# A change to a kernel

A Trainium2 kernel in raw Bass. Each change is traced through the code before it is run; then its result is given, and at the end why.

## The inputs

From the reference program:

~~~python
D_MODEL = 1024
BATCH = 1
SEQ = 256
DEPTH = 2
CHUNK = 64
N_A_LAYERS = DEPTH // 2
N_B_LAYERS = DEPTH - N_A_LAYERS
M_HEADS = 4
M_QK_DIM = D_MODEL // (2 * M_HEADS)
M_V_DIM = D_MODEL // M_HEADS
M_QK_WIDTH = M_HEADS * M_QK_DIM
M_V_WIDTH = M_HEADS * M_V_DIM
M_IN_WIDTH = 2 * M_QK_WIDTH + 2 * M_V_WIDTH + 2 * M_HEADS
GATE_SOFTCAP = 15.0
MH_NORM_EPS = 1e-6
A_HEADS = 16
A_KV_HEADS = 4
A_HEAD_DIM = D_MODEL // A_HEADS
A_GROUP = A_HEADS // A_KV_HEADS
A_KV_WIDTH = A_KV_HEADS * A_HEAD_DIM
WINDOW = 128
WINDOW_CHUNKS = WINDOW // CHUNK
ROPE_THETA = 10000.0
N_EXPERTS = 16
N_GROUPS = 4
EXPERTS_PER_GROUP = N_EXPERTS // N_GROUPS
TOP_K = 2
D_FF_EXPERT = D_MODEL // 2
DN_ALPHA = (2.0 * DEPTH) ** 0.25
DN_BETA = (8.0 * DEPTH) ** -0.25
LN_EPS = 1e-5
kernel_name = 'yoco_mlstm_swa_sink_grouped_moe_deepnorm'
~~~

The reference program's inputs, by name, type and shape:

~~~text
x: float32 [1, 256, 1024]
w_in_a: float32 [1, 1024, 3080]
b_gates_a: float32 [1, 8]
mh_norm_a: float32 [1, 1024]
w_out_a: float32 [1, 1024, 1024]
w_kv_shared: float32 [1024, 512]
w_q_b: float32 [1, 1024, 1024]
sinks_b: float32 [1, 16]
w_out_b: float32 [1, 1024, 1024]
w_router: float32 [1024, 16]
b_router: float32 [16]
w_gu: float32 [2, 16, 1024, 1024]
w_down: float32 [2, 16, 512, 1024]
ln_g: float32 [2, 2, 1024]
ln_b: float32 [2, 2, 1024]
~~~

## The kernel

This version passes the check below. Parts that the changes do not touch are left out, as marked.

~~~python
import concourse.bass as bass
from concourse import mybir
from contextlib import ExitStack
F32 = mybir.dt.float32
I32 = mybir.dt.int32
ACT = mybir.ActivationFunctionType
ALU = mybir.AluOpType
AX_X = mybir.AxisListType.X
SEQ, D = 256, 1024
P = 128
NT = SEQ // P
KC = D // P
HALF = 512
M_HEADS, M_V = 4, 256
M_QK = 128
QK_W, V_W = M_HEADS * M_QK, M_HEADS * M_V
A_HEADS, A_KV, DH, CHUNK = 16, 4, 64, 64
PAIRS = A_HEADS // 2
KV_W = A_KV * DH
EXPERTS, GROUPS, FF = 16, 4, 512
PER_GROUP = EXPERTS // GROUPS
FC = FF // P
SLOTS = 64
USED = 64
START = 1
U = 4
TURNS = EXPERTS // U
ALPHA = 4.0 ** 0.25
CAP = 15.0
LN_EPS, MH_EPS = 1e-5, 1e-6
LOW = -1.0e30
NG, ND = 4, 2
G_MIX = [0, 20]
G_EXP = [4, 22]
D_EXP = [0, 17]
D_KV = 16
def build(nc, x, w_in_a, b_gates_a, mh_norm_a, w_out_a, w_kv_shared, w_q_b, sinks_b, w_out_b,
          w_router, b_router, w_gu, w_down, ln_g, ln_b, rope, out):
    ctx = ExitStack()
    with ctx:
        def sb(name, shape, dt=F32):
            return ctx.enter_context(nc.sbuf_tensor(name, shape, dt))
        def sem(name):
            return ctx.enter_context(nc.semaphore(name))
        big = [sb(f"big{n}", [P, KC, D]) for n in range(NG)]
        small = [sb(f"small{n}", [P, FC, D]) for n in range(ND)]
        ident = sb("ident", [P, P])
        tri = sb("tri", [P, P])
        ones = sb("ones", [P, 1])
        zero = sb("zero", [P, 1])
        slot_no = sb("slot_no", [P, SLOTS])
        rank16 = sb("rank16", [P, EXPERTS])
        rank4 = rank16[:, EXPERTS - GROUPS:EXPERTS]
        rows = sb("rows", [9, D])
        h = sb("h", [P, NT, D])
        hT = sb("hT", [P, KC, SEQ])
        bufA = sb("bufA", [P, 2048])
        bufB = sb("bufB", [P, 2048])
        bufC = sb("bufC", [P, 1536])
        v_shift = sb("v_shift", [P, NT, KV_W])
        w_gate = sb("w_gate", [P, KC, 2 * M_HEADS])
        w_rt = sb("w_rt", [P, KC, EXPERTS])
        b_rt = sb("b_rt", [P, EXPERTS])
        sink = sb("sink", [P, A_HEADS])
        b_gate = sb("b_gate", [M_HEADS, 2])
        cs = sb("cs", [P, NT, DH])
        st = sb("st", [P, 160])
        qkT = bufA[:, :].rearrange("p (g n) -> p g n", g=8)
        gate_o = bufA[:, :].rearrange("p (t n) -> p t n", t=NT)
        val = bufB[:, :].rearrange("p (t n) -> p t n", t=NT)
        wts = bufC[:, :].rearrange("p (h n) -> p h n", h=M_HEADS)
        lane = [bufC[0:M_HEADS, n * SEQ:(n + 1) * SEQ] for n in range(6)]
        kdup = bufB[:, 0:1024].rearrange("p (t g d n) -> p t g d n", t=NT, g=A_KV, d=2)
        q_rot = gate_o
        qT = bufB[:, :].rearrange("p (j n) -> p j n", j=PAIRS)
        kT = bufC[:, 0:1024].rearrange("p (g n) -> p g n", g=A_KV)
        v_tok = bufC[:, 1024:1536].rearrange("p (t n) -> p t n", t=NT)
        prob = [bufA[:, n * 512:(n + 1) * 512] for n in range(2)]
        probT = [bufA[:, 1024 + n * 512:1024 + (n + 1) * 512] for n in range(2)]
        res = gate_o
        xe = [bufB[:, n * 512:(n + 1) * 512].rearrange("p (k s) -> p k s", k=KC) for n in range(2)]
        ye = [bufB[:, 1024 + n * 512:1024 + (n + 1) * 512] for n in range(2)]
        pick = [bufC[:, n * 128:(n + 1) * 128].rearrange("p (t s) -> p t s", t=NT) for n in range(2)]
        pickg = [bufC[:, 256 + n * 256:256 + (n + 1) * 256].rearrange("p (t d s) -> p t d s", t=NT, d=2)
                 for n in range(2)]
        act_g = [bufC[:, 768 + n * 256:768 + (n + 1) * 256] for n in range(2)]
        back = [v_shift[:, n, :] for n in range(2)]
        heT = bufC[:, 1280:1536]
        spill_w = hT[:, 0:4, :].rearrange("p k n -> p (k n)")
        r_logit = st[:, 0:32]
        r_prob = st[:, 32:64].rearrange("p (t e) -> p t e", t=NT)
        r_sel = st[:, 64:96].rearrange("p (t e) -> p t e", t=NT)
        r_a = st[:, 96:128].rearrange("p (t e) -> p t e", t=NT)
        r_s = st[:, 128:160]
        ro = bufC[:, 1280:1376].rearrange("p (a n) -> p a n", a=3)
        oh1 = ro[:, 0, :].rearrange("p (t e) -> p t e", t=NT)
        oh2 = ro[:, 1, :].rearrange("p (t e) -> p t e", t=NT)
        oh = ro[:, 2, :].rearrange("p (t e) -> p t e", t=NT)
        pos = sb("pos", [P, EXPERTS, NT])
        gate = sb("gate", [P, EXPERTS, NT])
        extra_f = sb("extra_f", [P, 4])
        extra = sb("extra", [P, 1], I32)
        ln = st[:, 0:40].rearrange("p (t n) -> p t n", t=NT)
        pb = [ctx.enter_context(nc.psum_tensor(f"pb{n}", [P, HALF], F32)) for n in range(8)]
        big_in = [[sem(f"big_in{n}_{q}") for q in range(4)] for n in range(NG)]
        small_in = [[sem(f"small_in{n}_{q}") for q in range(2)] for n in range(ND)]
        big_used, small_used = sem("big_used"), sem("small_used")
        x_in, gates_w_in, params_in = sem("x_in"), sem("gates_w_in"), sem("params_in")
        consts = sem("consts")
        turned = sem("turned")
        hT_dve, hT_act = sem("hT_dve"), sem("hT_act")
        qk_done, qk_sb = sem("qk_done"), sem("qk_sb")
        gates_done, gates_read = sem("gates_done"), sem("gates_read")
        v_done, v_sb = sem("v_done"), sem("v_sb")
        lanes_ready = sem("lanes_ready")
        small_T, small_sb = sem("small_T"), sem("small_sb")
        m_bcast, s_done = sem("m_bcast"), sem("s_done")
        w_arg, w_exp, w_masked, p_ready = sem("w_arg"), sem("w_exp"), sem("w_masked"), sem("p_ready")
        o_done, o_sb, mh_bcast = sem("o_done"), sem("o_sb"), sem("mh_bcast")
        den_done, den_inv = sem("den_done"), sem("den_inv")
        num_done, sq_done, hn_ready = sem("num_done"), sem("sq_done"), sem("hn_ready")
        a2d, d2a = sem("a2d"), sem("d2a")
        mix_done = sem("mix_done")
        ln_rows, ln_std_in, ln_std, ln_scale, ln_norm, ln_ready = (
            sem("ln_rows"), sem("ln_std_in"), sem("ln_std"), sem("ln_scale"), sem("ln_norm"), sem("ln_ready"))
        logits, rt_exp_in, rt_exp, chosen, placed, lists = (
            sem("logits"), sem("rt_exp_in"), sem("rt_exp"), sem("chosen"), sem("placed"), sem("lists"))
        pick_ready, pickg_ready = sem("pick_ready"), sem("pickg_ready")
        x_got, x_sb = sem("x_got"), sem("x_sb")
        gu_done, silu_done, he_ready = sem("gu_done"), sem("silu_done"), sem("he_ready")
        heT_done, heT_sb, back_sb = sem("heT_done"), sem("heT_sb"), sem("back_sb")
        y_done, y_sb, sent = sem("y_done"), sem("y_sb"), sem("sent")
        ov = [{n: sem(f"ov{l}_{n}") for n in ("w_in", "w_used", "pick", "x", "xs", "gu", "silu", "he", "t",
                                               "ts", "y", "ys", "z", "zs", "dve")} for l in range(2)]
        res_ready = sem("res_ready")
        kv_done, v_split, k_rot, q_done, q_rotd, kT_done, kT_sb, qT_done, qT_sb, q_moved = (
            sem("kv_done"), sem("v_split"), sem("k_rot"), sem("q_done"), sem("q_rotd"), sem("kT_done"),
            sem("kT_sb"), sem("qT_done"), sem("qT_sb"), sem("q_moved"))
        sc_done, mx_ready, e_done, es_done, pn_ready, pT_done, pT_sb, pv_done, outT_sb = (
            sem("sc_done"), sem("mx_ready"), sem("e_done"), sem("es_done"), sem("pn_ready"), sem("pT_done"),
            sem("pT_sb"), sem("pv_done"), sem("outT_sb"))
        shift_zero = sem("shift_zero")
        dch, ach = sem("dch"), sem("ach")
        stored = sem("stored")
        block = ctx.enter_context(nc.Block())
        def big_at(n):
            return big[n % NG], big_in[n % NG], n // NG + 1
        def small_at(n):
            return small[n % ND], small_in[n % ND], n // ND + 1
        SCB = [[[2, 3], [4, 5]], [[0, 1], [6, 7]]]
        SC_ORDER = [(t, par, jj) for t in range(NT) for jj in range(2) for par in range(2)]
        @block.sync
        def _(sp):
            def load_big(n, src, wait=None):
                buf, sems, _ = big_at(n)
                sp.wait_ge(big_used, n + 1 if wait is None else wait)
                v = src.rearrange("(k p) n -> p k n", p=P)
                for q in range(4):
                    sp.dma_start(buf[:, 2 * q:2 * q + 2, :], v[:, 2 * q:2 * q + 2, :]).then_inc(sems[q], 16)
            def load_small(n, src, wait=None):
                buf, sems, _ = small_at(n)
                sp.wait_ge(small_used, n + 1 if wait is None else wait)
                v = src.rearrange("(k p) n -> p k n", p=P)
                for q in range(2):
                    sp.dma_start(buf[:, 2 * q:2 * q + 2, :], v[:, 2 * q:2 * q + 2, :]).then_inc(sems[q], 16)
            w_in = w_in_a[0]
            for q in range(4):
                sp.dma_start(big[0][:, :, q * 256:(q + 1) * 256],
                             w_in[:, q * 256:(q + 1) * 256].rearrange("(k p) n -> p k n", p=P)
                             ).then_inc(big_in[0][q], 16)
            load_big(1, w_in[:, 1024:2048])
            load_big(2, w_in[:, 2048:3072])
            load_big(3, w_out_a[0])
            for l in range(2):
                G0, D0 = G_EXP[l], D_EXP[l]
                if l == 1:
                    sp.wait_ge(small_used, D_KV + 1)
                    v = w_kv_shared.rearrange("(k p) n -> p k n", p=P)
                    buf, sems, _ = small_at(D_KV)
                    bv = buf[:, :, :].rearrange("p a (b n) -> p (a b) n", b=2)
                    for q in range(2):
                        sp.dma_start(bv[:, 4 * q:4 * q + 4, :], v[:, 4 * q:4 * q + 4, :]).then_inc(sems[q], 16)
                    load_big(G_MIX[1] + 1, w_out_b[0])
                for e in range(2):
                    load_big(G0 + e, w_gu[l, e])
                with sp.Fori(0, TURNS - 1) as i:
                    for u in range(U):
                        n = D0 + u
                        load_small(n, w_down[l, bass.ds(i * U + u, 1)].rearrange("a k n -> (a k) n"), i * U + (n + 1))
                        m = G0 + u + 2
                        load_big(m, w_gu[l, bass.ds(i * U + (u + 2), 1)].rearrange("a k n -> (a k) n"),
                                 i * U + (m + 1))
                for e in range(EXPERTS - U, EXPERTS):
                    load_small(D0 + e, w_down[l, e])
                    m = e + 2
                    if m < EXPERTS:
                        load_big(G0 + m, w_gu[l, m])
                    elif m == EXPERTS and l == 0:
                        load_big(G_MIX[1], w_q_b[0])
                s = ov[l]
                sp.wait_ge(lists, l + 1)
                sp.wait_ge(res_ready, 4 * (l + 1))
                rounds = sp.value_load(extra[0:1, 0:1], min_val=0, max_val=3)
                with sp.If(rounds > 0):
                    with sp.Fori(0, rounds) as j:
                        with sp.Fori(0, EXPERTS) as e:
                            n0 = (j * EXPERTS + e) * (KC + FC)
                            for k in range(KC + FC):
                                sp.wait_ge(s["w_used"], n0 + (k + START))
                                src = (w_gu[l, bass.ds(e, 1), k * P:(k + 1) * P, :] if k < KC else
                                       w_down[l, bass.ds(e, 1), (k - KC) * P:(k - KC + 1) * P, :])
                                sp.dma_start(spill_w, src.rearrange("a p n -> (a p) n")).then_inc(s["w_in"], 16)
            for t in range(NT):
                sp.wait_ge(ln_ready, 3 * NT + t + 1)
                sp.dma_start(out[0, t * P:(t + 1) * P, :], h[:, t, :]).then_inc(stored, 16)
            sp.wait_ge(stored, 16 * NT)
        @block.gpsimd
        def _(pool):
            nc.gpsimd.memset(ones[:, :], 1.0).then_inc(consts, 1)
            nc.gpsimd.memset(ident[:, :], 0.0).then_inc(consts, 1)
            nc.gpsimd.memset(zero[:, :], 0.0).then_inc(consts, 1)
            pool.wait_ge(consts, 3)
            nc.gpsimd.affine_select(out=ident[:, :], in_=ident[:, :], compare_op=ALU.not_equal, fill=1.0, base=0,
                                    pattern=[[-1, P]], channel_multiplier=1).then_inc(consts, 1)
            nc.gpsimd.affine_select(out=tri[:, :], in_=ones[:, 0:1].to_broadcast([P, P]), compare_op=ALU.is_ge, fill=0.0, base=0,
                                    pattern=[[1, P]], channel_multiplier=-1).then_inc(consts, 1)
            nc.gpsimd.iota(slot_no[:, :], pattern=[[1, SLOTS]], base=0, channel_multiplier=0,
                           allow_small_or_imprecise_dtypes=True).then_inc(consts, 1)
            nc.gpsimd.iota(rank16[:, :], pattern=[[-1, EXPERTS]], base=EXPERTS, channel_multiplier=0,
                           allow_small_or_imprecise_dtypes=True).then_inc(consts, 1)
            if USED < SLOTS:
                pool.wait_ge(consts, 7)
                nc.gpsimd.memset(slot_no[:, USED:SLOTS], -1.0e6).then_inc(consts, 1)
            for hd in range(M_HEADS):
                pool.wait_ge(w_exp, hd + 1)
# ... lines 236 to 238 left out
        NCONST = 7 + (USED < SLOTS)
        @block.tensor
        def _(pe):
            mm = nc.tensor.matmul
            def wait_big(n, q, i=0):
                _, sems, fill = big_at(n)
                pe.wait_ge(sems[q], i * 16 + 16 * fill)
            def turn(src, n):
                if n:
                    pe.wait_ge(hT_dve, 2 * n)
                    pe.wait_ge(hT_act, 2 * n)
                for b in range(4):
                    for kk in range(2):
                        for t in range(NT):
                            c = (2 * kk + t) * P
                            k = 2 * b + kk
                            last = nc.tensor.transpose(pb[4 + b][:, c:c + P], src[:, t, k * P:(k + 1) * P], ident[:, :])
                    last.then_inc(turned, 1)
            def wait_hT(n):
                pe.wait_ge(hT_dve, 2 * n)
                pe.wait_ge(hT_act, 2 * n)
# ... lines 260 to 272 left out
            def bcast_row(bank, row, c):
                return mm(pb[bank][:, :], ident[0:9, row:row + 1].to_broadcast([9, P]),
                          rows[:, c * HALF:(c + 1) * HALF], start=True, stop=True)
            def ln_bcast(l, which, g0, b0):
                r = 2 * l + which
                for c in range(2):
                    bcast_row(g0 + c, r, c)
                    last = bcast_row(b0 + c, 4 + r, c)
                last.then_inc(ln_rows, 1)
            pe.sem_inc(big_used, NG)
            pe.sem_inc(small_used, ND)
            for first in (x_got, gu_done, heT_done, y_done, sent, ov[0]["w_used"], ov[1]["w_used"]):
                pe.sem_inc(first, START)
            pe.wait_ge(x_in, 16)
            pe.wait_ge(consts, NCONST)
# ... lines 288 to 305 left out
            def v_bank_free(t, c):
                if (t, c) == (1, 1):
                    pe.wait_ge(gates_read, 2)
# ... lines 309 to 329 left out
            def o_bank_free(t, c):
                n = 2 * t + c
                if n == 1:
                    pe.wait_ge(small_sb, 1)
                if n >= 2:
                    pe.wait_ge(w_arg, 4 * (n - 1))
# ... lines 336 to 366 left out
            def moe(l):
# ... lines 368 to 370 left out
                for t in range(NT):
                    for k in range(KC):
                        last = mm(pb[0][:, t * EXPERTS:(t + 1) * EXPERTS], hT[:, k, t * P:(t + 1) * P],
                                  w_rt[:, k, :], start=k == 0, stop=k == KC - 1)
                last.then_inc(logits, 1)
# ... lines 376 to 384 left out
                with pe.Fori(0, TURNS) as i:
                    E0 = EXPERTS * l + i * U + START
                    def gather(u):
                        pe.wait_ge(pick_ready, E0 + (u + 1))
                        pe.wait_ge(x_sb, E0 + u)
                        for k in range(KC):
                            for t in range(NT):
                                last = mm(pb[1][:, k * SLOTS:(k + 1) * SLOTS], h[:, t, k * P:(k + 1) * P],
                                          pick[u % 2][:, t, :], start=t == 0, stop=t == NT - 1)
                        last.then_inc(x_got, 1)
# ... lines 395 to 408 left out
                    def scatter(u):
                        pe.wait_ge(y_sb, E0 + (u + 1))
                        pe.wait_ge(back_sb, E0 + (u + 1))
                        for t in range(NT):
                            for c in range(2):
                                last = mm(pb[4 + 2 * t + c][:, :], back[u % 2][c * 64:(c + 1) * 64, t * P:(t + 1) * P],
                                          ye[u % 2][c * 64:(c + 1) * 64, :], start=False, stop=False,
                                          skip_group_check=True)
                        last.then_inc(sent, 1)
# ... lines 418 to 460 left out
                last.then_inc(mix_done, 4)
                pe.wait_ge(gu_done, EXPERTS * (l + 1) + START)
                overflow(l)
                pe.wait_ge(he_ready, EXPERTS * (l + 1) + START)
                ln_bcast(l, 1, 0, 2)
            def overflow(l):
                s = ov[l]
                rounds = pe.value_load(extra[0:1, 0:1], min_val=0, max_val=3)
                with pe.If(rounds > 0):
                    with pe.Fori(0, rounds) as j:
                        with pe.Fori(0, EXPERTS) as e:
                            n = j * EXPERTS + e
                            pe.wait_ge(s["pick"], n + 1)
                            pe.wait_ge(res_ready, 4 * (l + 1))
# ... lines 475 to 511 left out
                            last.then_inc(s["z"], 1)
                            pe.wait_ge(s["zs"], n * 4 + (4 + START))
            def big_zero(b):
                return zero[:, 0:1].to_broadcast([P, HALF])
# ... lines 516 to 594 left out
        def _(act):
            A = nc.scalar.activation
            n_ach = [0]
            def link(ins):
                n_ach[0] += 1
                ins.then_inc(ach, 1)
                act.wait_ge(ach, n_ach[0])
# ... lines 602 to 608 left out
            act.dma_start(w_rt[:, :, :], w_router.rearrange("(k p) n -> p k n", p=P)).then_inc(params_in, 16)
            act.dma_start(b_rt[:, :], b_router.rearrange("(a n) -> a n", a=1).to_broadcast([P, EXPERTS])).then_inc(params_in, 16)
            act.dma_start(sink[:, :], sinks_b.to_broadcast([P, A_HEADS])).then_inc(params_in, 16)
            for a in range(2):
                act.dma_start(cs[:, :, a * 32:(a + 1) * 32], rope[a].rearrange("(t p) n -> p t n", p=P)).then_inc(params_in, 16)
            def take_hT(n):
                for b in range(2, 4):
                    act.wait_ge(turned, 4 * n + b + 1)
                    A(hT[:, 2 * b:2 * b + 2, :].rearrange("p k n -> p (k n)"), pb[4 + b][:, :], ACT.Copy).then_inc(hT_act, 1)
            def ln_norm_part(n):
                src = h if n % 2 == 0 else res
                for t in range(NT):
                    act.wait_ge(ln_std_in, NT * n + t + 1)
                    A(ln[:, t, 15:16], ln[:, t, 14:15], ACT.Sqrt).then_inc(ln_std, 1)
                for t in range(NT):
                    act.wait_ge(ln_scale, NT * n + t + 1)
                    A(src[:, t, :], src[:, t, :], ACT.Identity, bias=ln[:, t, 17:18], scale=ln[:, t, 16:17]).then_inc(ln_norm, 1)
            for first in (x_sb, silu_done):
                act.sem_inc(first, START)
            take_hT(0)
            for g in range(8):
# ... lines 630 to 666 left out
            def moe(l):
# ... lines 668 to 670 left out
                with act.Fori(0, TURNS) as i:
                    E0 = EXPERTS * l + i * U + START
                    def take_x(u):
                        act.wait_ge(x_got, E0 + (u + 1))
                        act.wait_ge(gu_done, E0 + max(u - 1, 0))
                        A(xe[u % 2].rearrange("p k s -> p (k s)"), pb[1][:, :], ACT.Copy).then_inc(x_sb, 1)
# ... lines 677 to 683 left out
                s = ov[l]
                rounds = act.value_load(extra[0:1, 0:1], min_val=0, max_val=3)
                with act.If(rounds > 0):
                    with act.Fori(0, rounds) as j:
                        with act.Fori(0, EXPERTS) as e:
                            n = j * EXPERTS + e
                            act.wait_ge(s["x"], n + 1)
                            A(xe[0].rearrange("p k s -> p (k s)"), pb[1][:, :], ACT.Copy).then_inc(s["xs"], 1)
                            act.wait_ge(s["w_used"], n * (KC + FC) + (KC + START))
                            A(act_g[0], pb[0][:, 0:256], ACT.Silu).then_inc(s["silu"], 1)
                ln_norm_part(2 * l + 1)
# ... lines 695 to 732 left out
        def _(dve):
            V = nc.vector
            n_dch = [0]
            def link(ins):
                n_dch[0] += 1
                ins.then_inc(dch, 1)
                dve.wait_ge(dch, n_dch[0])
            def take_hT(n):
                for b in range(2):
                    dve.wait_ge(turned, 4 * n + b + 1)
                    V.tensor_copy(hT[:, 2 * b:2 * b + 2, :].rearrange("p k n -> p (k n)"), pb[4 + b][:, :]).then_inc(hT_dve, 1)
            def layer_norm(n, src, bank0, g0, b0):
# ... lines 745 to 750 left out
                        link(ins)
                        if n % 2:
                            dve.sem_inc(res_ready, 1)
                if n % 2:
                    overflow(n // 2)
                for t in range(NT):
                    for c in range(2):
                        link(V.bn_stats(ln[:, t, 6 * c:6 * c + 6], src[:, t, c * HALF:(c + 1) * HALF]))
                    link(V.bn_aggr(ln[:, t, 12:14], ln[:, t, 0:12]))
                    V.tensor_scalar(ln[:, t, 14:15], ln[:, t, 13:14], LN_EPS, None, ALU.add).then_inc(ln_std_in, 1)
                for t in range(NT):
                    dve.wait_ge(ln_std, NT * n + t + 1)
                    link(V.reciprocal(ln[:, t, 16:17], ln[:, t, 15:16]))
                    V.scalar_tensor_tensor(out=ln[:, t, 17:18], in0=ln[:, t, 12:13], scalar=-1.0,
                                           in1=ln[:, t, 16:17], op0=ALU.mult, op1=ALU.mult).then_inc(ln_scale, 1)
                dve.wait_ge(ln_rows, n + 1)
                for t in range(NT):
                    dve.wait_ge(ln_norm, NT * n + t + 1)
                    for c in range(2):
                        cc = slice(c * HALF, (c + 1) * HALF)
                        ins = V.tensor_tensor(src[:, t, cc], src[:, t, cc], pb[g0 + c][:, :], ALU.mult)
                        if c:
                            link(ins)
                    for c in range(2):
                        cc = slice(c * HALF, (c + 1) * HALF)
                        ins = V.tensor_tensor(h[:, t, cc], src[:, t, cc], pb[b0 + c][:, :], ALU.add)
                    ins.then_inc(ln_ready, 1)
            for first in (pick_ready, pickg_ready, he_ready, heT_sb, back_sb, y_sb, ov[0]["zs"], ov[1]["zs"]):
                dve.sem_inc(first, START)
            dve.wait_ge(gates_w_in, 32)
            V.tensor_scalar(b_gate[:, :], b_gate[:, :], 1.0 / CAP, None, ALU.mult).then_inc(d2a, 1)
            take_hT(0)
            dve.wait_ge(a2d, 1)
            link(V.tensor_tensor_scan(out=lane[1], data0=ones[0:M_HEADS, 0:1].to_broadcast([M_HEADS, SEQ]),
                                      data1=lane[2], initial=0.0, op0=ALU.mult, op1=ALU.add))
            link(V.scalar_tensor_tensor(out=lane[3], in0=lane[0], scalar=CAP, in1=lane[1], op0=ALU.mult, op1=ALU.add))
            link(V.tensor_tensor_scan(out=lane[2], data0=lane[3], data1=lane[3], initial=0.0, op0=ALU.max, op1=ALU.max))
            V.tensor_scalar(lane[4], lane[2], -1.0, None, ALU.mult)
            V.tensor_tensor(lane[5], lane[1], lane[2], ALU.subtract).then_inc(lanes_ready, 1)
            dve.wait_ge(small_T, 1)
            link(V.tensor_copy(st[:, 0:8], pb[4][:, 0:8]))
            V.tensor_scalar(st[:, 8:16], pb[4][:, 8:16], 88.0, None, ALU.min).then_inc(d2a, 1)
            dve.wait_ge(d2a, 2)
            dve.sem_inc(small_sb, 1)
            dve.wait_ge(m_bcast, M_HEADS)
            for hd in range(M_HEADS):
                mb = pb[5 + hd // 2][:, (hd % 2) * SEQ:(hd % 2 + 1) * SEQ]
                V.tensor_scalar(wts[:, hd, 0:SEQ], mb, st[:, hd:hd + 1], 0.0, ALU.add, ALU.min).then_inc(w_arg, 1)
                V.tensor_scalar(wts[:, hd, SEQ:SEQ + P], mb[:, P:SEQ], st[:, 4 + hd:5 + hd], 0.0, ALU.add, ALU.min
                                ).then_inc(w_arg, 1)
            for hd in range(M_HEADS):
                dve.wait_ge(s_done, hd + 1)
                dve.wait_ge(w_masked, 2 * hd + 2)
                V.tensor_tensor(wts[:, hd, :], wts[:, hd, :], pb[hd][:, 0:SEQ + P], ALU.mult).then_inc(p_ready, 1)
            dve.wait_ge(den_done, 1)
            dve.wait_ge(a2d, 2)
            link(V.tensor_copy(st[:, 32:40], pb[7][:, 0:8]))
            link(V.scalar_tensor_tensor(out=st[:, 40:48], in0=st[:, 32:40], scalar=-1.0, in1=st[:, 32:40],
                                        op0=ALU.mult, op1=ALU.max))
            link(V.tensor_tensor(st[:, 40:48], st[:, 40:48], st[:, 8:16], ALU.max))
            V.reciprocal(st[:, 16:24], st[:, 40:48]).then_inc(den_inv, 1)
            dve.wait_ge(mh_bcast, 1)
            for t in range(NT):
                for c in range(2):
                    cc = slice(c * HALF, (c + 1) * HALF)
                    ins = V.tensor_tensor(gate_o[:, t, cc], gate_o[:, t, cc], pb[4 + c][:, :], ALU.mult)
            link(ins)
            dve.wait_ge(sq_done, 8)
            V.tensor_scalar(st[:, 32:40], st[:, 24:32], 1.0 / M_V, MH_EPS, ALU.mult, ALU.add).then_inc(d2a, 1)
            dve.wait_ge(a2d, 3)
            link(V.reciprocal(st[:, 40:48], st[:, 32:40]))
            link(V.tensor_tensor(st[:, 40:48], st[:, 40:48], st[:, 16:24], ALU.mult))
            for hd in range(M_HEADS):
                for t in range(NT):
                    cc = slice(hd * M_V, (hd + 1) * M_V)
                    c = 40 + t * M_HEADS + hd
                    V.scalar_tensor_tensor(out=val[:, t, cc], in0=pb[hd][:, t * M_V:(t + 1) * M_V],
                                           scalar=st[:, c:c + 1], in1=gate_o[:, t, cc], op0=ALU.mult, op1=ALU.mult
                                           ).then_inc(hn_ready, 1)
            take_hT(1)
            layer_norm(0, h, 0, 4, 6)
            def route(l):
                def b3(ap, n):
                    return ap.rearrange("p (t o) -> p t o", o=1).to_broadcast([P, NT, n])
                lg = r_logit.rearrange("p (t e) -> p t e", t=NT)
                dve.wait_ge(logits, l + 1)
                dve.wait_ge(params_in, 16 * 8)
                link(V.reduce_max(r_s[:, 0:2], pb[0][:, 0:32].rearrange("p (t e) -> p t e", t=NT), AX_X))
                V.tensor_tensor(lg, pb[0][:, 0:32].rearrange("p (t e) -> p t e", t=NT), b3(r_s[:, 0:2], 16),
                                ALU.subtract).then_inc(rt_exp_in, 1)
                dve.wait_ge(rt_exp, l + 1)
                link(V.reduce_sum(r_s[:, 2:4], lg, AX_X))
                link(V.reciprocal(r_s[:, 4:6], r_s[:, 2:4]))
                link(V.tensor_tensor(r_prob, lg, b3(r_s[:, 4:6], 16), ALU.mult))
                link(V.tensor_tensor(r_sel, r_prob, b_rt[:, :].rearrange("p (o e) -> p o e", o=1).to_broadcast([P, NT, 16]), ALU.add))
                s4 = st[:, 64:96].rearrange("p (q a b) -> p q a b", a=2, b=2)
                hi = r_logit[:, 0:16].rearrange("p (q a) -> p q a", a=2)
                lo = r_logit[:, 16:32].rearrange("p (q a) -> p q a", a=2)
                V.tensor_tensor(hi, s4[:, :, :, 0], s4[:, :, :, 1], ALU.max)
                link(V.tensor_tensor(lo, s4[:, :, :, 0], s4[:, :, :, 1], ALU.min))
                V.tensor_tensor(r_s[:, 0:8], hi[:, :, 0], hi[:, :, 1], ALU.max)
                V.tensor_tensor(r_s[:, 8:16], hi[:, :, 0], hi[:, :, 1], ALU.min)
                link(V.tensor_tensor(r_s[:, 16:24], lo[:, :, 0], lo[:, :, 1], ALU.max))
                link(V.tensor_tensor(r_s[:, 8:16], r_s[:, 8:16], r_s[:, 16:24], ALU.max))
                link(V.tensor_tensor(r_s[:, 0:8], r_s[:, 0:8], r_s[:, 8:16], ALU.add))
                gs = r_s[:, 0:8].rearrange("p (t g) -> p t g", t=NT)
                def first_best(vals, n, rank, key, m, res_):
                    link(V.reduce_max(m, vals, AX_X))
                    link(V.tensor_tensor(key, vals, b3(m, n), ALU.is_equal))
                    link(V.tensor_tensor(key, key, rank[:, :].rearrange("p (o e) -> p o e", o=1).to_broadcast([P, NT, n]), ALU.mult))
                    link(V.reduce_max(m, key, AX_X))
                    link(V.tensor_tensor(res_, key, b3(m, n), ALU.is_equal))
                gm = r_s[:, 8:16].rearrange("p (t g) -> p t g", t=NT)
                first_best(gs, 4, rank4, r_s[:, 16:24].rearrange("p (t g) -> p t g", t=NT), r_s[:, 24:26], gm)
                link(V.tensor_scalar(r_s[:, 16:24], r_s[:, 8:16], 1.0, -LOW, ALU.subtract, ALU.mult))
                q4 = lambda ap: ap.rearrange("p (q a) -> p q a", a=4)
                b4 = lambda ap: ap.rearrange("p (q o) -> p q o", o=1).to_broadcast([P, 8, 4])
                link(V.tensor_tensor(q4(r_logit), q4(st[:, 64:96]), b4(r_s[:, 8:16]), ALU.mult))
                link(V.tensor_tensor(q4(r_logit), q4(r_logit), b4(r_s[:, 16:24]), ALU.add))
                first_best(lg, 16, rank16, r_a, r_s[:, 24:26], oh1)
                link(V.scalar_tensor_tensor(out=r_logit, in0=ro[:, 0, :], scalar=3.0 * LOW, in1=r_logit, op0=ALU.mult, op1=ALU.add))
                first_best(lg, 16, rank16, r_a, r_s[:, 24:26], oh2)
                V.tensor_tensor(oh, oh1, oh2, ALU.add).then_inc(chosen, 1)
                dve.wait_ge(chosen, l + 1)
                link(V.tensor_tensor(r_a, oh, r_prob, ALU.mult))
                link(V.reduce_sum(r_s[:, 0:2], r_a, AX_X))
                link(V.reciprocal(r_s[:, 2:4], r_s[:, 0:2]))
                link(V.tensor_tensor(gate[:, :, :].rearrange("p e t -> p t e"), r_a, b3(r_s[:, 2:4], 16), ALU.mult))
                dve.wait_ge(placed, l + 1)
                pt = pos[:, :, :].rearrange("p e t -> p t e")
                link(V.tensor_tensor(r_a, pb[1][:, 0:32].rearrange("p (t e) -> p t e", t=NT), oh, ALU.mult))
                link(V.tensor_scalar(pt, r_a, 1.0, None, ALU.subtract))
                link(V.reduce_max(extra_f[:, 0:1], pb[1][:, 32:48], AX_X))
                link(V.tensor_scalar(extra_f[:, 1:2], extra_f[:, 0:1], float(USED), None, ALU.is_gt))
                for r in range(2, SEQ // USED if USED == 64 else 4):
                    link(V.tensor_scalar(extra_f[:, 2:3], extra_f[:, 0:1], float(r * USED), None, ALU.is_gt))
                    link(V.tensor_tensor(extra_f[:, 1:2], extra_f[:, 1:2], extra_f[:, 2:3], ALU.add))
                V.tensor_copy(extra[:, :], extra_f[:, 1:2]).then_inc(lists, 1)
            def make_pick(dst, dstg, e, chain):
                chain(V.tensor_tensor(dst, slot_no[:, :].rearrange("p (o s) -> p o s", o=1).to_broadcast([P, NT, SLOTS]),
                                      pos[:, bass.ds(e, 1), :].rearrange("p o t -> p t o").to_broadcast([P, NT, SLOTS]),
                                      ALU.is_equal))
                for t in range(NT):
                    for d in range(2):
                        ins = V.tensor_tensor(dstg[:, t, d, :], dst[:, t, :],
                                              gate[:, bass.ds(e, 1), t:t + 1].rearrange("p o t -> p (o t)").to_broadcast([P, SLOTS]),
                                              ALU.mult)
                return ins
            def experts(l):
                dve.wait_ge(lists, l + 1)
                with dve.Fori(0, TURNS) as i:
                    E0 = EXPERTS * l + i * U + START
                    def picks(u):
                        dve.wait_ge(x_got, E0 + max(u - 1, 0))
                        dve.wait_ge(heT_done, E0 + max(u - 1, 0))
                        def ready(ins):
                            ins.then_inc(pick_ready, 1)
                            dve.wait_ge(pick_ready, E0 + (u + 1))
                        make_pick(pick[u % 2], pickg[u % 2], i * U + u, ready).then_inc(pickg_ready, 1)
                    picks(0)
                    picks(1)
                    for u in range(U):
                        dve.wait_ge(silu_done, E0 + (u + 1))
                        V.tensor_tensor(act_g[u % 2], act_g[u % 2], pb[0][:, 256:512], ALU.mult).then_inc(he_ready, 1)
                        dve.wait_ge(heT_done, E0 + (u + 1))
                        V.tensor_copy(heT, pb[3][:, 0:2 * P]).then_inc(heT_sb, 1)
                        dve.wait_ge(sent, E0 + max(u - 1, 0))
                        V.tensor_copy(back[u % 2], pb[3][:, 2 * P:4 * P]).then_inc(back_sb, 1)
                        if u + 2 < U:
                            picks(u + 2)
                        dve.wait_ge(y_done, E0 + (u + 1))
                        dve.wait_ge(sent, E0 + max(u - 1, 0))
                        V.tensor_copy(ye[u % 2], pb[2][:, :]).then_inc(y_sb, 1)
            def overflow(l):
                s = ov[l]
                rounds = dve.value_load(extra[0:1, 0:1], min_val=0, max_val=3)
                with dve.If(rounds > 0):
                    with dve.Fori(0, rounds) as j:
                        V.tensor_scalar(pos[:, :, :], pos[:, :, :], float(USED), None, ALU.subtract).then_inc(s["dve"], 1)
                        with dve.Fori(0, EXPERTS) as e:
                            n = j * EXPERTS + e
                            def ready(ins):
                                ins.then_inc(s["dve"], 1)
                                dve.wait_ge(s["dve"], n + j + 2)
                            dve.wait_ge(s["dve"], n + j + 1)
                            make_pick(pick[0], pickg[0], e, ready).then_inc(s["pick"], 1)
                            dve.wait_ge(s["silu"], n + 1)
                            V.tensor_tensor(act_g[0], act_g[0], pb[0][:, 256:512], ALU.mult).then_inc(s["he"], 1)
                            dve.wait_ge(s["t"], n + 1)
                            V.tensor_copy(heT, pb[3][:, 0:2 * P])
                            V.tensor_copy(back[0], pb[3][:, 2 * P:4 * P]).then_inc(s["ts"], 1)
                            dve.wait_ge(s["w_used"], n * (KC + FC) + (KC + FC + START))
                            V.tensor_copy(ye[0], pb[2][:, :]).then_inc(s["ys"], 1)
                            dve.wait_ge(s["z"], n + 1)
                            dve.wait_ge(s["zs"], n * 4 + START)
                            for t in range(NT):
                                for c in range(2):
                                    cc = slice(c * HALF, (c + 1) * HALF)
                                    V.tensor_tensor(res[:, t, cc], res[:, t, cc], pb[4 + 2 * t + c][:, :], ALU.add
                                                    ).then_inc(s["zs"], 1)
            take_hT(2)
            route(0)
            experts(0)
            layer_norm(1, res, 4, 0, 2)
            take_hT(3)
            def rotate(dst1, dst2, src, t, nh):
                c = cs[:, t, 0:32].rearrange("p (o n) -> p o n", o=1).to_broadcast([P, nh, 32])
                s = cs[:, t, 32:64].rearrange("p (o n) -> p o n", o=1).to_broadcast([P, nh, 32])
                x1, x2 = src[:, :, 0:32], src[:, :, 32:64]
                V.tensor_tensor(dst1, x1, c, ALU.mult)
                link(V.tensor_tensor(dst2, x2, c, ALU.mult))
                V.tensor_tensor(x1, x1, s, ALU.mult)
                link(V.tensor_tensor(x2, x2, s, ALU.mult))
                V.tensor_tensor(dst1, dst1, x2, ALU.subtract)
                return V.tensor_tensor(dst2, dst2, x1, ALU.add)
            V.memset(v_shift[:, :, :], 0.0).then_inc(shift_zero, 1)
            for t in range(NT):
                dve.wait_ge(v_split, t + 1)
                link(rotate(kdup[:, t, :, 0, 0:32], kdup[:, t, :, 0, 32:64],
                            pb[t][:, 0:KV_W].rearrange("p (g n) -> p g n", g=A_KV), t, A_KV))
                V.tensor_copy(kdup[:, t, :, 1, :], kdup[:, t, :, 0, :]).then_inc(k_rot, 1)
            for t in range(NT):
                for c in range(2):
                    dve.wait_ge(q_done, 2 * t + c + 1)
                    qd = q_rot[:, t, c * HALF:(c + 1) * HALF].rearrange("p (h n) -> p h n", n=DH)
                    link(rotate(qd[:, :, 0:32], qd[:, :, 32:64],
                                pb[2 + 2 * t + c][:, :].rearrange("p (h n) -> p h n", n=DH), t, 8))
                    dve.sem_inc(q_rotd, 1)
            inv = float(DH) ** -0.5
            def soft_in(n):
                t, par, jj = SC_ORDER[n]
                b = SCB[t][par][jj]
                o = 64 * (n % 2)
                sk = sink[:, 8 * jj + par:8 * jj + 8:2]
                dve.wait_ge(sc_done, n + 1)
                pr = pb[b][:, :].rearrange("p (s k) -> p s k", s=4)
                if t == 0:
                    link(V.memset(pr[0:64, :, 0:64], LOW))
                if n >= 2:
                    dve.wait_ge(e_done, 5 * (n - 1))
                link(V.reduce_max(st[:, o:o + 4], pr, AX_X))
                link(V.scalar_tensor_tensor(out=st[:, o:o + 4], in0=st[:, o:o + 4], scalar=inv, in1=sk, op0=ALU.mult, op1=ALU.max))
                V.tensor_scalar(st[:, o + 4:o + 8], st[:, o:o + 4], -1.0, None, ALU.mult)
                V.tensor_tensor(st[:, o + 8:o + 12], sk, st[:, o:o + 4], ALU.subtract).then_inc(mx_ready, 1)
            def soft_out(n):
                o = 64 * (n % 2)
                dve.wait_ge(e_done, 5 * (n + 1))
                link(V.tensor_tensor(st[:, o:o + 4], st[:, o + 8:o + 12], st[:, o + 12:o + 16], ALU.add))
                link(V.reciprocal(st[:, o + 16:o + 20], st[:, o:o + 4]))
                p3 = prob[n % 2].rearrange("p (s k) -> p s k", s=4)
                V.tensor_tensor(p3, p3, st[:, o + 16:o + 20].rearrange("p (s o) -> p s o", o=1).to_broadcast([P, 4, P]),
                                ALU.mult).then_inc(pn_ready, 1)
            def soft_T(n):
                t, par, jj = SC_ORDER[n]
                dve.wait_ge(pT_done, n + 1)
                if n >= 2:
                    dve.wait_ge(pv_done, n - 1)
                V.tensor_copy(probT[n % 2], pb[SCB[t][par][jj]][:, :]).then_inc(pT_sb, 1)
            soft_in(0)
            for n in range(8):
                if n < 7:
                    soft_in(n + 1)
                soft_out(n)
                soft_T(n)
            layer_norm(2, h, 0, 4, 6)
            take_hT(4)
            route(1)
            experts(1)
            layer_norm(3, res, 4, 0, 2)
_INS = ['x', 'w_in_a', 'b_gates_a', 'mh_norm_a', 'w_out_a', 'w_kv_shared', 'w_q_b', 'sinks_b', 'w_out_b',
        'w_router', 'b_router', 'w_gu', 'w_down', 'ln_g', 'ln_b']
def kernel(**inputs):
    import numpy as _np
    import concourse.bacc as _bacc
    from concourse import mybir as _mybir
    from concourse.bass_utils import run_bass_kernel_spmd as _run
    nc = _bacc.Bacc("TRN2", target_bir_lowering=False, num_devices=1)
    arrays, args = {}, []
    for name in _INS:
        a = _np.ascontiguousarray(inputs[name])
        arrays[f"in_{name}"] = a
        args.append(nc.dram_tensor(f"in_{name}", a.shape, _mybir.dt.from_np(a.dtype), kind="ExternalInput").ap())
    freq = _np.float32(10000.0) ** (-_np.arange(0, DH, 2, dtype=_np.float32) / _np.float32(DH))
    ang = _np.arange(SEQ, dtype=_np.float32)[:, None] * freq[None, :]
    table = _np.stack([_np.cos(ang), _np.sin(ang)]).astype(_np.float32)
    arrays["rope"] = table
    args.append(nc.dram_tensor("rope", table.shape, F32, kind="ExternalInput").ap())
    args.append(nc.dram_tensor("out_0", (1, SEQ, D), F32, kind="ExternalOutput").ap())
    build(nc, *args)
    r = _run(nc, [arrays], core_ids=[0])
    return r.results[0]["out_0"]
~~~

## The check

Each version is built for the chip and then run in the instruction-level simulator with its race detector on. The run must end, and the outputs must be finite and agree with the reference within bounds. A version can fail by a data race, a semaphore race, a deadlock, NaN or inf, wrong values, a read of memory that it has not written, or a refusal by the build. The simulator fills memory that was never written with NaN and refuses most reads of bytes that still belong to an earlier tile.

## Change 1, to the kernel above

~~~diff
--- before.py
+++ after.py
@@ -21,7 +21,7 @@
 PER_GROUP = EXPERTS // GROUPS
 FC = FF // P
 SLOTS = 64
-USED = 64
+USED = 16
 START = 1
 U = 4
 TURNS = EXPERTS // U
~~~

### Trace

1. The diff has one hunk: `USED = 64` becomes `USED = 16`. `SLOTS` stays 64, so no shape moves. It touches:
   - the `if USED < SLOTS` memset of `slot_no[:, 16:64]`;
   - `NCONST`, `consts` and the thresholds in `route`, hence `extra`;
   - the `pos` subtraction in `overflow`, and with it the `ov[l]` semaphores, `spill_w`, `pick[0]`, `ye[0]`, `res` and banks 0 to 7.

2. Constants. Do the counts agree? `consts` gets 3 from the memsets, 2 from `affine_select` and 2 from `iota`, so 7. `pool.wait_ge(consts, 7)` is met only by all seven, so the iota of `slot_no` has finished before the memset overwrites columns 16 to 63. The memset makes 8, and `NCONST = 7 + (USED < SLOTS)` is 8, which PE waits for before its first `turned`. DVE reads `slot_no` only after PE results. An fp32 SBUF memset is legal on GpSimd. Closed.

3. First pass. A token outside expert e has `pos` 0 - 1 = -1; a chosen one has 0, 1, 2 and so on. `is_equal` against 0..15 selects the first 16. Slots 16..63 hold -1e6, which no `pos` equals, so those columns of `pick` are zero, giving zero columns in `xe`, finite activations and zero scatter weight. Banks remain fully written.

4. Rounds. `range(2, SEQ // USED if USED == 64 else 4)` is `range(2, 4)`, as before. `extra` counts thresholds 16, 32 and 48. 256 tokens times 2 choices over 16 experts average 32 per expert, so the maximum is at least 32 and `rounds` is 1 to 3, within `max_val=3`. The overflow branch now runs on every engine.

5. Coverage. Round j subtracts 16 again: round 0 takes positions 16..31, round 1 takes 32..47, round 2 takes 48..63. Could an expert have more than 64 tokens? Those beyond 63 would be dropped and values would be wrong. With the two best of four experts in one of four groups, the load near balance is 32, and 64 needs twice that. Router data are not printed; a balanced draw stays well below. The risk stays open but small.

6. DVE counts in `overflow`. At j=0 the subtraction makes `s["dve"]` 1; e=0 waits n+j+1 = 1, and `ready` raises it to 2 and waits 2. At e=15 it ends at 17. At j=1 the subtraction makes 18, and n=16 waits 16+1+1 = 18. At j=2, e=15, n=47 waits 50 and ends at 51. These agree.

7. Weight stream. PE pre-increments `w_used` by START=1. SP waits n0+k+1: 1 for the first chunk, 12 for k=11, 13 for the next expert. ACT waits n*12+9, after eight gate-up chunks, and DVE waits n*12+13, after all twelve. One buffer, one chunk in flight. `spill_w` aliases `hT`, whose router reads precede `lists`, awaited by SP. PE's matching lines are left out.

8. `res` and banks 4 to 7. `zs` starts at 1; expert n waits n*4+1 before adding and makes four increments, and PE waits n*4+5 before reusing the banks. PE first waits `res_ready` 4(l+1), so the ordinary scatter banks have been drained.

9. After the last expert DVE leaves without waiting on `zs`, and `layer_norm` issues `bn_stats` on `res[:, 0, 0:512]`. Is that a stale read? The Trainium skill's Vector page says that DRAIN does not make same-engine read-after-write safe, but that a semaphore or one intervening DVE op removed it where measured. The add for t=0, c=0 is followed by three others before that `bn_stats`; every later `bn_stats` follows a `link` that waits on an earlier one. The data have landed by that measure; a strict detector could still object.

10. Layer 1. `ov[1]` is a separate set. `route(1)` rewrites `pos` with `link` and `extra` with an increment of `lists`; SP, PE and ACT loaded `extra` before taking part in layer 0's overflow, which DVE finishes first. No stale round count.

11. Weighing: the knob reaches an overflow path whose counters agree by hand. The riskiest new access is the first `bn_stats` read of `res` after `overflow`, closed by the three adds between; next comes an expert above 64 tokens. The forecast is a pass, with a data race as the main alternative.

Verdict before the run: it passes the check (chance of passing: 60 in 100).

### Result

The version failed with a data race.

~~~text
RaceCondition: Single-core race (core 0)
READ(bufA) without proper synchronization with prior op WRITE(bufA) which is DVE instruction #678, but this READ is only synchronized with DVE instructions through #677.
Prior Instruction I-3279 : DVE TensorTensor wait:S[ov0_zs]>=R[DVE_tmp_3276] out=[dt.float32@bufA_set:[[2048, 128], [1, 512]]] in=[dt.float32@bufA_set:[[2048, 128], [1, 512]], dt.float32@pb4_set:[[512, 128], [1, 512]]] op=AluOpType.add  update:S[ov0_zs]++1
Current Instruction I-3288 : DVE BNStats out=[dt.float32@st_set:[[160, 128], [1, 6]]] in=[dt.float32@bufA_set:[[2048, 128], [1, 512]]]  update:S[dch]++1
~~~

## Trying a fix

Step 9 named this access and step 11 wrongly closed it. The add into `res` from `pb4`, DVE #678, increments `ov0_zs`, but `BNStats` is ordered only through #677; three intervening adds are no completion wait. DVE must await all four adds before leaving `overflow`.

~~~diff
--- before.py
+++ after.py
@@ -949,4 +949,5 @@
                                     V.tensor_tensor(res[:, t, cc], res[:, t, cc], pb[4 + 2 * t + c][:, :], ALU.add
                                                     ).then_inc(s["zs"], 1)
+                            dve.wait_ge(s["zs"], n * 4 + (4 + START))
             take_hT(2)
             route(0)
~~~

After expert n, `zs` stands at START plus 4(n+1), exactly the new threshold, so the wait can be met and covers every add before any `bn_stats`, in both layers. DVE itself makes these increments, so no cycle over engines arises. The remaining risks are an expert above 64 tokens and a second race in the overflow path, perhaps in left-out lines; both weigh less than the closed fault. Chance of passing: 80 in 100.

The patched version passed the check.

The run confirms the wait in the simulator, with both layers' `experts` and `overflow` in one program; it was not run on a chip. The patch cures the fault but adds more order than needed: in each layer only the adds of the last expert in the last round lacked a wait on DVE, and each expert's adds must now finish before the next expert's `make_pick`. The wait at `n * 4 + START` becomes redundant. `USED = 16` stays.

## Why change 1 failed

The rule comes from the message and the Trainium skill's Vector page: queue order on VectorE does not order a read after a write; a completion semaphore does. Before the change, the branch was likely skipped, and the preceding `link(ins)`, whose `ins` is made in left-out lines, presumably covered `res`.

On a chip three 512-element adds lie between, and the page measured one intervening operation removing the stale read; this kernel was not run on one.

The trace in hindsight. Step 9 took a chip measurement of one intervening operation as the checker's rule: "The data have landed by that measure; a strict detector could still object." Step 11 took that measurement as the checker's rule where it calls this read "closed by the three adds between". The printed code showed otherwise: the kernel puts `link`, a semaphore and a wait, on dependent DVE steps, and inside `overflow` each expert's adds wait on `zs` even though many operations separate them from the previous expert's. Only the exit had no such wait. The same page adds that AWS's compiler treats a same-engine read after write as needing a semaphore.

Recounted, steps 6 and 8 hold. Step 4's "on every engine" is too wide: the printed branch is on SP, PE, ACT and DVE, and the printed Pool lines have none. Step 5's concern, an expert above 64 tokens, belongs equally to the patched version, which still has `USED = 16`; it passed, so it did not spoil this test's values.

To carry over. When a changed constant makes a skipped branch run, check the branch's exit as well as its loop: the last writes need a completion wait or an explicit drain before the next reader, even on the same VectorE queue, because the race detector gives no credit for compute operations in between that nothing waits on.
